# A change to a kernel

A Trainium2 kernel in Tile. Each change is traced through the code before it is run; then its result is given, and at the end why.

## The inputs

From the reference program:

~~~python
D_MODEL = 1024
BATCH = 1
SEQ = 256
DEPTH = 2
N_MIXERS = 2
N_RG_LAYERS = (DEPTH + 1) // 2
N_NSA_LAYERS = DEPTH // 2
RMS_EPS = 1e-6
D_FF = 4 * D_MODEL
D_RNN = D_MODEL
RG_BLOCKS = 4
RG_BLOCK_W = D_RNN // RG_BLOCKS
CONV_W = 4
RG_C = 8.0
N_HEADS = 16
HEAD_DIM = D_MODEL // N_HEADS
N_KV_GROUPS = 4
HEADS_PER_GROUP = N_HEADS // N_KV_GROUPS
CMP_LEN = 32
CMP_STRIDE = 16
CMP_RATIO = CMP_LEN // CMP_STRIDE
SLC_LEN = 64
N_SELECT = 16
WINDOW = 512
Q_BLOCK = 128
Q_COLS = N_HEADS * HEAD_DIM
KV_COLS = N_KV_GROUPS * HEAD_DIM
GATE_COLS = 3 * N_HEADS
NSA_IN_COLS = Q_COLS + 6 * KV_COLS + GATE_COLS
ALIBI_MAX = 8.0
NEG_INF = -1e30
FORCE_BONUS = 1e4
kernel_name = 'hybrid_rglru_nsa_trunk'
~~~

The reference program's inputs, by name, type and shape:

~~~text
x: float32 [1, 256, 1024]
norm_mix: float32 [2, 1024]
norm_ffn: float32 [2, 1024]
norm_final: float32 [1024]
rg_w_in: float32 [1, 1024, 2048]
rg_conv_w: float32 [1, 4, 1024]
rg_conv_b: float32 [1, 1024]
rg_w_a: float32 [1, 4, 256, 256]
rg_b_a: float32 [1, 1024]
rg_w_x: float32 [1, 4, 256, 256]
rg_b_x: float32 [1, 1024]
rg_lambda: float32 [1, 1024]
rg_w_out: float32 [1, 1024, 1024]
nsa_w_in: float32 [1, 1024, 2608]
nsa_b_gate: float32 [1, 48]
nsa_pe_k: float32 [1, 32, 64]
nsa_pe_v: float32 [1, 32, 64]
nsa_w1_k: float32 [1, 2048, 64]
nsa_w2_k: float32 [1, 64, 64]
nsa_w1_v: float32 [1, 2048, 64]
nsa_w2_v: float32 [1, 64, 64]
nsa_w_out: float32 [1, 1024, 1024]
mlp_w_up: float32 [2, 1024, 4096]
mlp_w_down: float32 [2, 4096, 1024]
~~~

## The kernel

This version passes the check below.

~~~python
from contextlib import ExitStack
import numpy as np
import concourse.bass as bass
import concourse.tile as tile
from concourse import mybir
from concourse._compat import with_exitstack
F32 = mybir.dt.float32
F32R = mybir.dt.float32r
AF = mybir.ActivationFunctionType
OP = mybir.AluOpType
AX = mybir.AxisListType
PSUM = bass.MemoryType.PSUM
P = 128
S = 256
D = 1024
KC = D // P
NF = 32
NH = 16
NEG = -1e30
EPS = 1e-6
NVCOL = 560
NB = 15
NCP = 16
V_GM, V_GF, V_GL = 0, 16, 32
V_CW, V_CB, V_BA, V_BX, V_LAM = 40, 72, 80, 88, 96
V_PEK, V_PEV, V_BG = 104, 120, 136
V_N = 184
C_ID, C_D0, C_D1, C_DC, C_MC, C_BM, C_QS, C_SL = 0, 128, 256, 512, 544, 576, 584, 592
C_N = 608
def weight_pieces():
    order = []
    for m in range(4):
        order.append(("in", 8 + m))
    order.append(("gate", 0))
    order += [("in", 12), ("in", 13), ("gate", 1), ("in", 14), ("in", 15), ("gate", 2),
              ("in", 0), ("in", 1), ("gate", 3)]
    order += [("in", m) for m in range(2, 8)]
    order += [("out", m) for m in range(8)]
    order += mlp_pieces(0)
    order += [("ck", 0), ("ck", 1), ("cv", 0), ("cv", 1), ("ks", 0), ("kw", 0), ("w1k", 0)]
    order += [("v", i) for i in range(4)]
    order += [("w1v", 0)]
    order += [("q", m) for m in range(4)]
    order += [("ks", 1), ("kw", 1)]
    order += [("q", m) for m in range(4, 8)]
    order += [("o0", m) for m in range(4)]
    order += [("o1", m) for m in range(4)]
    order += mlp_pieces(1)
    return order
def mlp_pieces(i):
    return [("up%d" % i, m) for m in range(NF)] + [("dn%d" % i, m * 4 + j) for m in range(8) for j in range(4)]
def piece_cols(name):
    return 2 * NVCOL if name == "v" else 1024
@with_exitstack
def trunk_kernel(ctx: ExitStack, tc: tile.TileContext, x_in, vec_in, const_in, w2_in, wts, out):
    nc = tc.nc
    ctx.enter_context(tc.manual_schedule())
    pe, dve, act, pool = nc.tensor, nc.vector, nc.scalar, nc.gpsimd
    consts = ctx.enter_context(tc.tile_pool(name="consts", bufs=1))
    xpool = ctx.enter_context(tc.tile_pool(name="xres", bufs=1))
    hpool = ctx.enter_context(tc.tile_pool(name="hsplit", bufs=1))
    raw = ctx.enter_context(tc.tile_pool(name="raw", bufs=5))
    wsp = ctx.enter_context(tc.tile_pool(name="wsplit", bufs=7))
    spool = ctx.enter_context(tc.tile_pool(name="stats", bufs=1))
    order = weight_pieces()
    offs = np.concatenate([[0], np.cumsum([P * piece_cols(n) for n, _ in order])]).tolist()
    state = {"dma": 0, "split": 0, "get": 0}
    raws, ready = {}, {}
    WMAX = 2 * NVCOL
    def issue():
        i = state["dma"]
        if i >= len(order):
            return
        n = piece_cols(order[i][0])
        t = raw.tile([P, WMAX], F32, name="raw", tag="raw")
        nc.sync.dma_start(t[:, :n], wts[offs[i]:offs[i + 1]].rearrange("(p n) -> p n", p=P))
        raws[i] = t
        state["dma"] += 1
    def split(lo_eng=None):
        i = state["split"]
        if i >= len(order):
            return
        while state["dma"] <= min(i + 4, len(order) - 1):
            issue()
        n = piece_cols(order[i][0])
        r = raws.pop(i)
        hi = wsp.tile([P, WMAX], F32R, name="whi", tag="whi")
        lo = wsp.tile([P, WMAX], F32R, name="wlo", tag="wlo")
        act.copy(hi[:, :n], r[:, :n])
        (lo_eng or dve).tensor_tensor(lo[:, :n], r[:, :n], hi[:, :n].bitcast(F32), op=OP.subtract)
        ready[i] = (hi, lo)
        state["split"] += 1
    def get(name, idx):
        i = state["get"]
        assert order[i] == (name, idx), (order[i], name, idx)
        state["get"] += 1
        return ready.pop(i)
    def mm3(ps, wh, wl, xh, xl, start, stop):
        pe.matmul(ps, wh, xh, start=start, stop=False)
        pe.matmul(ps, wh, xl, start=False, stop=False)
        pe.matmul(ps, wl, xh, start=False, stop=stop)
    vec = consts.tile([P, V_N], F32, name="vec")
    nc.scalar.dma_start(vec, vec_in)
    xt = xpool.tile([P, KC, S], F32, name="xt")
    nc.scalar.dma_start(xt, x_in)
    cst = consts.tile([P, C_N], F32, name="cst")
    nc.gpsimd.dma_start(cst, const_in)
    w2raw = consts.tile([64, 192], F32, name="w2raw")
    nc.gpsimd.dma_start(w2raw, w2_in)
    ones = consts.tile([P, P], F32, name="ones")
    pool.memset(ones, 1.0)
    epst = consts.tile([P, 1], F32, name="epst")
    pool.memset(epst, EPS)
    hh = hpool.tile([P, KC, S], F32R, name="hh")
    hl = hpool.tile([P, KC, S], F32R, name="hl")
    acc = spool.tile([P, S], F32, name="acc")
    rstd = spool.tile([P, S + 2], F32, name="rstd")
    def chunk_stats(m):
        if m == 0:
            pool.tensor_tensor(acc, xt[:, 0], xt[:, 0], op=OP.mult)
        else:
            sq = spool.tile([P, S], F32, name="sq", tag="sq", bufs=2)
            pool.tensor_tensor(sq, xt[:, m], xt[:, m], op=OP.mult)
            pool.tensor_tensor(acc, acc, sq, op=OP.add)
    def chunk_h(m, gcol):
        g = vec[:, gcol + m:gcol + m + 1]
        act.activation(hh[:, m], xt[:, m], AF.Identity, scale=g)
        dve.scalar_tensor_tensor(hl[:, m], xt[:, m], g, hh[:, m].bitcast(F32), op0=OP.mult, op1=OP.subtract)
    def stats_mm(ps, natural=False):
        pe.matmul(ps[:, :S], ones, acc, start=True, stop=True)
        if natural:
            for i in range(2):
                pe.matmul(ps[:, S + i:S + i + 1], acc[:, i * P:(i + 1) * P], ones[:, 0:1], start=True, stop=True)
    def stats_fin(ps, natural=False):
        n = S + 2 if natural else S
        act.activation(rstd[:, :n], ps[:, :n], AF.Sqrt, bias=epst, scale=1.0 / D)
        dve.reciprocal(rstd[:, :n], rstd[:, :n])
    rs = rstd[:, :S]
    def proj(z, name, idx, kk=None, after_first=None):
        wh, wl = get(name, idx)
        for k in range(KC):
            w = slice(k * P, (k + 1) * P)
            mm3(z, wh[:, w], wl[:, w], hh[:, k], hl[:, k], k == 0, k == KC - 1)
    def residual(z, m):
        dve.tensor_tensor(xt[:, m], xt[:, m], z, op=OP.add)
    for _ in range(4):
        issue()
    for k in range(KC):
        chunk_stats(k)
        chunk_h(k, V_GM)
        if k == 1:
            split()
    for _ in range(4):
        split()
    with ExitStack() as ph:
        rg = ph.enter_context(tc.tile_pool(name="rg", bufs=1))
        tmp = ph.enter_context(tc.tile_pool(name="rgtmp", bufs=2))
        zps = ph.enter_context(tc.tile_pool(name="rgz", bufs=6, space=PSUM))
        sps = ph.enter_context(tc.tile_pool(name="rgs", bufs=1, space=PSUM))
        lam = vec[:, V_LAM:V_LAM + 8]
        sp = rg.tile([P, 8], F32, name="sp")
        nsp = rg.tile([P, 8], F32, name="nsp")
        e8 = rg.tile([P, 8], F32, name="e8")
        s8 = rg.tile([P, 8], F32, name="s8")
        s2 = rg.tile([P, 8], F32, name="s2")
        ac = rg.tile([P, 8], F32, name="ac")
        dve.scalar_tensor_tensor(e8, lam, -1.0, lam, op0=OP.mult, op1=OP.max)
        act.activation(e8, e8, AF.Exp, scale=-1.0)
        dve.tensor_scalar(s8, e8, 2.0, None, op0=OP.add)
        dve.reciprocal(s8, s8)
        dve.tensor_tensor(s8, s8, e8, op=OP.mult)
        dve.tensor_tensor(s2, s8, s8, op=OP.mult)
        NT = 9
        dve.tensor_scalar(ac, s2, 1.0 / (2 * NT + 1), 1.0 / (2 * NT - 1), op0=OP.mult, op1=OP.add)
        for j in range(NT - 2, -1, -1):
            dve.tensor_tensor(ac, ac, s2, op=OP.mult)
            dve.tensor_scalar(ac, ac, 1.0 / (2 * j + 1), None, op0=OP.add)
        dve.tensor_tensor(ac, ac, s8, op=OP.mult)
        dve.tensor_scalar(sp, lam, -1.0, 0.0, op0=OP.mult, op1=OP.max)
        dve.scalar_tensor_tensor(sp, ac, 2.0, sp, op0=OP.mult, op1=OP.add)
        dve.tensor_scalar(nsp, sp, -8.0, None, op0=OP.mult)
        dve.tensor_scalar(sp, sp, 8.0, None, op0=OP.mult)
        st = sps.tile([P, 512], F32, name="st", tag="st")
        r_t, i_t, t_t, a_t, y_t = ({} for _ in range(5))
        xb, xbh, xbl = {}, {}, {}
        def rtile(d, key, name, bufs=8, dt=F32):
            d[key] = rg.tile([P, S], dt, name=name, tag=name, bufs=bufs)
            return d[key]
        def xb_chunk(m):
            z = zps.tile([P, S], F32, name="z", tag="z")
            proj(z, "in", 8 + m)
            if m == 0:
                stats_mm(st)
                stats_fin(st)
            split()
            xp = tmp.tile([P, S + 3], F32, name="xp", tag="xp")
            pool.memset(xp[:, :3], 0.0)
            dve.tensor_tensor(xp[:, 3:], z, rs, op=OP.mult)
            c = rtile(xb, m, "xb", bufs=4)
            cw = lambda i: vec[:, V_CW + i * 8 + m:V_CW + i * 8 + m + 1]
            act.activation(c, xp[:, 3:], AF.Identity, bias=vec[:, V_CB + m:V_CB + m + 1], scale=cw(3))
            for i in range(3):
                dve.scalar_tensor_tensor(c, xp[:, i:i + S], cw(i), c, op0=OP.mult, op1=OP.add)
            hi, lo = rtile(xbh, m, "xbh", dt=F32R), rtile(xbl, m, "xbl", dt=F32R)
            act.copy(hi, c)
            dve.tensor_tensor(lo, c, hi.bitcast(F32), op=OP.subtract)
        def gate_block(b):
            wh, wl = get("gate", b)
            for mo in range(2):
                m = 2 * b + mo
                for which in range(2):
                    z = zps.tile([P, S], F32, name="z", tag="z")
                    for k in range(2):
                        o = ((which * 2 + mo) * 2 + k) * P
                        mm3(z, wh[:, o:o + P], wl[:, o:o + P], xbh[2 * b + k], xbl[2 * b + k], k == 0, k == 1)
                    if which == 0:
                        act.activation(rtile(r_t, m, "r", bufs=8), z, AF.Sigmoid, bias=vec[:, V_BA + m:V_BA + m + 1])
                    else:
                        act.activation(rtile(i_t, m, "i"), z, AF.Sigmoid, bias=vec[:, V_BX + m:V_BX + m + 1])
                pool.tensor_tensor(i_t[m], i_t[m], xb[m], op=OP.mult)
                act.activation(rtile(t_t, m, "t"), r_t[m], AF.Tanh, scale=sp[:, m:m + 1])
            split()
        def lru_exp(ms):
            for m in ms:
                a_t[m] = r_t[m]
                act.activation(a_t[m], r_t[m], AF.Exp, scale=nsp[:, m:m + 1])
            for m in ms:
                a2 = tmp.tile([P, S], F32, name="a2", tag="a2")
                act.activation(a2, a_t[m], AF.Square)
                dve.scalar_tensor_tensor(t_t[m], a2, 1.0, t_t[m], op0=OP.add, op1=OP.mult)
        def lru_scan(ms):
            for m in ms:
                act.activation(t_t[m], t_t[m], AF.Sqrt)
            for m in ms:
                dve.tensor_tensor(i_t[m], i_t[m], t_t[m], op=OP.mult)
                dve.tensor_tensor_scan(t_t[m], a_t[m], i_t[m], 0.0, op0=OP.mult, op1=OP.add)
        def y_chunk(m):
            z = zps.tile([P, S], F32, name="z", tag="z")
            proj(z, "in", m)
            split()
            dve.tensor_tensor(rtile(y_t, m, "y"), z, rs, op=OP.mult)
        ph_, pl_ = {}, {}
        def y_gelu(ms):
            for m in ms:
                act.activation(y_t[m], y_t[m], AF.Gelu_apprx_tanh)
            for m in ms:
                pool.tensor_tensor(y_t[m], y_t[m], t_t[m], op=OP.mult)
                hi, lo = rtile(ph_, m, "xbh", dt=F32R), rtile(pl_, m, "xbl", dt=F32R)
                act.copy(hi, y_t[m])
                dve.tensor_tensor(lo, y_t[m], hi.bitcast(F32), op=OP.subtract)
        for m in range(4):
            xb_chunk(m)
        gate_block(0)
        xb_chunk(4)
        xb_chunk(5)
        gate_block(1)
        xb_chunk(6)
        xb_chunk(7)
        gate_block(2)
        y_chunk(0)
        y_chunk(1)
        gate_block(3)
        lru_exp(range(8))
        y_chunk(2)
        lru_scan(range(8))
        for m in range(3, 8):
            y_chunk(m)
            if m == 4:
                y_gelu(range(0, 4))
        y_gelu(range(4, 8))
        for m in range(8):
            z = zps.tile([P, S], F32, name="z", tag="z")
            wh, wl = get("out", m)
            for k in range(KC):
                w = slice(k * P, (k + 1) * P)
                mm3(z, wh[:, w], wl[:, w], ph_[k], pl_[k], k == 0, k == KC - 1)
            split()
            residual(z, m)
            chunk_h(m, V_GF)
            chunk_stats(m)
    def mlp(layer, epilogue):
        with ExitStack() as ph:
            up = ph.enter_context(tc.tile_pool(name="up%d" % layer, bufs=1))
            tmp = ph.enter_context(tc.tile_pool(name="mtmp%d" % layer, bufs=2))
            zps = ph.enter_context(tc.tile_pool(name="mz%d" % layer, bufs=6, space=PSUM))
            sps = ph.enter_context(tc.tile_pool(name="ms%d" % layer, bufs=1, space=PSUM))
            uh = [up.tile([P, S], F32R, name="uh", tag="uh", bufs=NF) for _ in range(NF)]
            ul = [up.tile([P, S], F32R, name="ul", tag="ul", bufs=NF) for _ in range(NF)]
            st = sps.tile([P, 512], F32, name="st", tag="st")
            for m in range(NF):
                z = zps.tile([P, S], F32, name="z", tag="z")
                proj(z, "up%d" % layer, m)
                if m == 0:
                    stats_mm(st)
                    stats_fin(st)
                split()
                t = tmp.tile([P, S], F32, name="t", tag="t")
                dve.scalar_tensor_tensor(t, z, 0.0, rs, op0=OP.max, op1=OP.mult)
                u = tmp.tile([P, S], F32, name="u", tag="u")
                act.activation(u, t, AF.Square)
                act.activation(uh[m], t, AF.Square)
                dve.tensor_tensor(ul[m], u, uh[m].bitcast(F32), op=OP.subtract)
            for m in range(8):
                z = zps.tile([P, S], F32, name="z", tag="z")
                for j in range(4):
                    wh, wl = get("dn%d" % layer, m * 4 + j)
                    for k in range(8):
                        w = slice(k * P, (k + 1) * P)
                        mm3(z, wh[:, w], wl[:, w], uh[j * 8 + k], ul[j * 8 + k],
                            j == 0 and k == 0, j == 3 and k == 7)
                    split()
                residual(z, m)
                epilogue(m)
    def to_mix(m):
        chunk_h(m, V_GM + 8)
        chunk_stats(m)
    mlp(0, to_mix)
    with ExitStack() as ph:
        at = ph.enter_context(tc.tile_pool(name="at", bufs=1))
        fps = ph.enter_context(tc.tile_pool(name="fz", bufs=2, space=PSUM))
        kh = at.tile([P, 4, 2 * S + NCP], F32R, name="kh")
        kl = at.tile([P, 4, 2 * S + NCP], F32R, name="kl")
        pool.memset(kl.bitcast(F32), 0.0)
        vh = at.tile([P, 2, 2, S], F32R, name="vh")
        vl = at.tile([P, 2, 2, S], F32R, name="vl")
        gts = at.tile([P, 2, NH, 3], F32, name="gts")
        bdh = [at.tile([P, 512], F32R, name="bdh%d" % p) for p in range(2)]
        bdl = [at.tile([P, 512], F32R, name="bdl%d" % p) for p in range(2)]
        identf = cst[:, C_ID:C_ID + P]
        idr = at.tile([P, P], F32R, name="idr")
        dmr = at.tile([P, P + S], F32R, name="dmr")
        act.copy(idr, identf)
        act.copy(dmr, cst[:, C_D0:C_D0 + P + S])
        sa = [None] * 8
        sb = [None] * 8
        def qchunk(c, z):
            t = at.tile([P, S], F32, name="qt", tag="t", bufs=2)
            dve.scalar_tensor_tensor(t, z, cst[:, C_QS + c:C_QS + c + 1], rs, op0=OP.mult, op1=OP.mult)
            a = sa[c] = at.tile([P, S], F32R, name="sa", tag="sa", bufs=6)
            b = sb[c] = at.tile([P, S], F32R, name="sb", tag="sb", bufs=6)
            act.copy(a[:64], t[:64])
            act.copy(b[64:], t[64:])
            dve.tensor_tensor(a[64:], t[:64], a[:64].bitcast(F32), op=OP.subtract)
            dve.tensor_tensor(b[:64], t[64:], b[64:].bitcast(F32), op=OP.subtract)
        def kchunk(gp, br, z):
            t = at.tile([P, S], F32, name="kt", tag="t", bufs=2)
            dve.tensor_tensor(t, z, rs, op=OP.mult)
            cs = slice(br * S, (br + 1) * S)
            for hf in range(2):
                own, oth = slice(hf * 64, hf * 64 + 64), slice(64 - hf * 64, 128 - hf * 64)
                g = gp * 2 + hf
                act.copy(kh[own, g, cs], t[own])
                act.copy(kh[oth, g, cs], t[own])
                dve.tensor_tensor(kl[own, g, cs], t[own], kh[own, g, cs].bitcast(F32), op=OP.subtract)
        with ExitStack() as pre:
            ct = pre.enter_context(tc.tile_pool(name="ct", bufs=1))
            pps = pre.enter_context(tc.tile_pool(name="pre_ps", bufs=1, space=PSUM))
            st = pps.tile([P, 512], F32, name="st", tag="m", bufs=2)
            ZW = 62
            def compress_z(zf, gp, z):
                for hf in range(2):
                    g = gp * 2 + hf
                    own = slice(hf * 64, hf * 64 + 64)
                    dst = zf[:, g * NB:(g + 1) * NB].rearrange("p n l -> p (n l)")
                    dve.tensor_tensor(dst[:64], z[own, :240], rs[own, :240], op=OP.mult)
                    dve.tensor_tensor(dst[64:], z[own, 16:], rs[own, 16:], op=OP.mult)
            def compress_split(which, zf):
                pecol = V_PEK if which == 0 else V_PEV
                pool.tensor_copy(zf[:, 60], vec[:, pecol:pecol + 16])
                pool.memset(zf[:, 61], 0.0)
                zh = ct.tile([P, ZW, 16], F32R, name="zh", tag="zh%d" % which)
                zl = ct.tile([P, ZW, 16], F32R, name="zl", tag="zl%d" % which)
                act.copy(zh, zf)
                dve.tensor_tensor(zl, zf, zh.bitcast(F32), op=OP.subtract)
                return zh, zl
            def compress_mm(which, zh, zl):
                wh, wl = get("w1k" if which == 0 else "w1v", 0)
                hp = pps.tile([64, 512], F32, name="hp", tag="m", bufs=2)
                for l in range(16):
                    w = slice(l * 64, (l + 1) * 64)
                    mm3(hp[:, :ZW], wh[:, w], wl[:, w], zh[:, :, l], zl[:, :, l], l == 0, l == 15)
                split()
                cb = ct.tile([64, 2], F32, name="cb", tag="cb%d" % which)
                dve.tensor_copy(cb, hp[:, 60:62])
                hid = ct.tile([64, 4, NCP], F32, name="hid", tag="hid%d" % which)
                pool.memset(hid, 0.0)
                act.activation(hid[:, :, :NB], hp[:, :60].rearrange("p (g n) -> p g n", g=4),
                               AF.Gelu_apprx_tanh, bias=cb[:, 0:1])
                return hid
            w2h = ct.tile([64, 192], F32R, name="w2h")
            w2l = ct.tile([64, 192], F32R, name="w2l")
            act.copy(w2h, w2raw)
            dve.tensor_tensor(w2l, w2raw, w2h.bitcast(F32), op=OP.subtract)
            def kc_out(hid):
                h_h = ct.tile([64, 4 * NCP], F32R, name="hkh")
                h_l = ct.tile([64, 4 * NCP], F32R, name="hkl")
                hf_ = hid.rearrange("p g n -> p (g n)")
                act.copy(h_h, hf_)
                dve.tensor_tensor(h_l, hf_, h_h.bitcast(F32), op=OP.subtract)
                o = pps.tile([P, 4 * NCP], F32, name="kco", tag="m", bufs=2)
                mm3(o, w2h[:, :P], w2l[:, :P], h_h, h_l, True, True)
                o4 = o.rearrange("p (g n) -> p g n", g=4)
                act.copy(kh[:, :, 2 * S:], o4)
                for hf in range(2):
                    own = slice(hf * 64, hf * 64 + 64)
                    dve.tensor_tensor(kl[own, hf::2, 2 * S:], o4[own, hf::2],
                                      kh[own, hf::2, 2 * S:].bitcast(F32), op=OP.subtract)
            def vc_out(hid):
                rep = ct.tile([64, 4, 4, NCP], F32R, name="hvh")
                repl = ct.tile([64, 4, 4, NCP], F32R, name="hvl")
                hb = hid[:, :, None, :].to_broadcast([64, 4, 4, NCP])
                for g in range(4):
                    hb = hid[:, g, None, :].to_broadcast([64, 4, NCP])
                    act.copy(rep[:, g], hb)
                    dve.tensor_tensor(repl[:, g], hb, rep[:, g].bitcast(F32), op=OP.subtract)
                for p in range(2):
                    lh = rep[:, 2 * p:2 * p + 2].rearrange("p g c n -> p (g c n)")
                    ll = repl[:, 2 * p:2 * p + 2].rearrange("p g c n -> p (g c n)")
                    o = pps.tile([P, 64], F32, name="vco", tag="m", bufs=2)
                    mm3(o, lh, ll, w2h[:, P:], w2l[:, P:], True, True)
                    bd = ct.tile([P, 8, 64], F32, name="bd", tag="bd")
                    dve.tensor_tensor(bd, o[:, None, :].to_broadcast([P, 8, 64]),
                                      cst[:, C_BM:C_BM + 8, None].to_broadcast([P, 8, 64]), op=OP.mult)
                    bf = bd.rearrange("p j e -> p (j e)")
                    act.copy(bdh[p], bf)
                    dve.tensor_tensor(bdl[p], bf, bdh[p].bitcast(F32), op=OP.subtract)
            zks = []
            for i, nm in enumerate(("ck", "cv")):
                zf = ct.tile([P, ZW, 16], F32, name="zf", tag="zf")
                for gp in range(2):
                    z = fps.tile([P, S], F32, name="z", tag="z")
                    proj(z, nm, gp)
                    if i == 0 and gp == 0:
                        stats_mm(st, True)
                        stats_fin(st, True)
                    split()
                    compress_z(zf, gp, z)
                zks.append(compress_split(i, zf))
            zk, zv = zks
            for br, nm in enumerate(("ks", "kw")):
                z = fps.tile([P, S], F32, name="z", tag="z")
                proj(z, nm, 0)
                split()
                kchunk(0, br, z)
            hid_k = compress_mm(0, *zk)
            vz = [[pps.tile([P, 512], F32, name="vz", tag="vz%d%d" % (h, b)) for b in range(2)] for h in range(2)]
            for i in range(4):
                wh, wl = get("v", i)
                for kk in range(2):
                    k = 2 * i + kk
                    for h in range(2):
                        ts_ = slice(h * P, (h + 1) * P)
                        for b, (c0, n) in enumerate(((0, S + 48), (S + 48, S))):
                            ws = slice(kk * NVCOL + c0, kk * NVCOL + c0 + n)
                            ps = vz[h][b][:, :n]
                            pe.matmul(ps, hh[:, k, ts_], wh[:, ws], start=(k == 0), stop=False)
                            pe.matmul(ps, hh[:, k, ts_], wl[:, ws], start=False, stop=False)
                            pe.matmul(ps, hl[:, k, ts_], wh[:, ws], start=False, stop=(k == KC - 1))
                split()
                if i == 0:
                    kc_out(hid_k)
            for h in range(2):
                rc = rstd[:, S + h:S + h + 1]
                dve.scalar_tensor_tensor(gts[:, h].rearrange("p a b -> p (a b)"), vz[h][0][:, S:S + 48], rc,
                                         vec[:, V_BG:V_BG + 48], op0=OP.mult, op1=OP.add)
                for b in range(2):
                    act.activation(vh[:, h, b], vz[h][b][:, :S], AF.Identity, scale=rc)
                    dve.scalar_tensor_tensor(vl[:, h, b], vz[h][b][:, :S], rc, vh[:, h, b].bitcast(F32),
                                             op0=OP.mult, op1=OP.subtract)
            gflat = gts.rearrange("p h a b -> p (h a b)")
            hid_v = compress_mm(1, *zv)
            act.activation(gflat, gflat, AF.Sigmoid)
            for c in range(4):
                z = fps.tile([P, S], F32, name="z", tag="z")
                proj(z, "q", c)
                if c == 0:
                    vc_out(hid_v)
                split()
                qchunk(c, z)
        at2 = ph.enter_context(tc.tile_pool(name="at2", bufs=1))
        s0p = ph.enter_context(tc.tile_pool(name="s0p", bufs=1, space=PSUM))
        s1p = ph.enter_context(tc.tile_pool(name="s1p", bufs=1, space=PSUM))
        app = ph.enter_context(tc.tile_pool(name="app", bufs=1, space=PSUM))
        oh = [at2.tile([P, S], F32R, name="oh", tag="oh", bufs=8) for _ in range(8)]
        ol = [at2.tile([P, S], F32R, name="ol", tag="ol", bufs=8) for _ in range(8)]
        pch, pcl = [None, None], [None, None]
        heads = [(p, c, hf) for p in range(2) for c in range(4) for hf in range(2)]
        pt_, pth_, ptl_ = {}, {}, {}
        def cmp_softmax(p):
            sc = app.tile([P, 8, 2, NCP], F32, name="sc", tag="ct")
            for c in range(4):
                for hf in range(2):
                    x = (sb if hf else sa)[4 * p + c]
                    g = 2 * p + hf
                    for qc in range(2):
                        o = sc[:, hf * 4 + c, qc]
                        qs = slice(qc * P, (qc + 1) * P)
                        pe.matmul(o, x[:, qs], kh[:, g, 2 * S:], start=True, stop=False)
                        pe.matmul(o, x[:, qs], kl[:, g, 2 * S:], start=False, stop=True)
            s = at2.tile([P, 8, 2, NCP], F32, name="cs", tag="cs", bufs=1)
            dc = cst[:, None, C_DC:C_DC + 32].to_broadcast([P, 8, 32])
            mc = cst[:, None, C_MC:C_MC + 32].to_broadcast([P, 8, 32])
            sl = cst[:, C_SL + 8 * p:C_SL + 8 * p + 8, None].to_broadcast([P, 8, 32])
            f3 = lambda t: t.rearrange("p j q n -> p j (q n)")
            f2 = lambda t: t.rearrange("p j q n -> p (j q) n")
            dve.tensor_tensor(f3(s), f3(sc), dc, op=OP.add)
            mx = at2.tile([P, 16], F32, name="cmx", tag="cmx", bufs=1)
            dve.tensor_reduce(mx, f2(s), axis=AX.X, op=OP.max)
            dve.tensor_tensor(f2(s), f2(s), mx[:, :, None].to_broadcast([P, 16, NCP]), op=OP.subtract)
            dve.tensor_tensor(f3(s), f3(s), sl, op=OP.mult)
            act.activation(f3(s), f3(s), AF.Exp)
            dve.tensor_tensor(f3(s), f3(s), mc, op=OP.mult)
            dve.tensor_reduce(mx, f2(s), axis=AX.X, op=OP.add)
            dve.tensor_scalar(mx, mx, 1e-30, None, op0=OP.max)
            dve.reciprocal(mx, mx)
            for g in range(2):
                h0 = (2 * p + g) * 4
                dve.tensor_tensor(mx[:, g * 8:(g + 1) * 8].rearrange("p (c q) -> p c q", c=4),
                                  mx[:, g * 8:(g + 1) * 8].rearrange("p (c q) -> p c q", c=4),
                                  gts[:, :, h0:h0 + 4, 0].rearrange("p q c -> p c q"), op=OP.mult)
            sq_ = at2.tile([P, 2, 8, NCP], F32, name="cs2", tag="cs2", bufs=1)
            for qc in range(2):
                dve.tensor_tensor(sq_[:, qc], s[:, :, qc],
                                  mx.rearrange("p (j q) -> p j q", q=2)[:, :, qc, None].to_broadcast([P, 8, NCP]),
                                  op=OP.mult)
            return sq_
        def cmp_transpose(p, sq_):
            ct_ = app.tile([P, S], F32, name="ctp", tag="ct")
            for qc in range(2):
                pe.transpose(ct_[:, qc * P:(qc + 1) * P], sq_[:, qc].rearrange("p j n -> p (j n)"), identf)
            pch[p] = at2.tile([P, S], F32R, name="pch", tag="pch", bufs=1)
            pcl[p] = at2.tile([P, S], F32R, name="pcl", tag="pcl", bufs=1)
            act.copy(pch[p], ct_)
            dve.tensor_tensor(pcl[p], ct_, pch[p].bitcast(F32), op=OP.subtract)
        def scores(s):
            p, c, hf = heads[s]
            g = 2 * p + hf
            h = g * 4 + c
            slope = float(2.0 ** (-8.0 * (h + 1) / 16))
            x = (sb if hf else sa)[4 * p + c]
            mx = at2.tile([P, 8], F32, name="mx", tag="mx", bufs=2)
            sm = at2.tile([P, 8], F32, name="sm", tag="sm", bufs=2)
            pt = at2.tile([P, 6 * P], F32, name="pt", tag="pt", bufs=2)
            pt_[s] = (pt, sm, h)
            for qc in range(2):
                nk = (qc + 1) * P
                sp_ = (s1p if qc else s0p).tile([P, 2, nk], F32, name="s%d" % qc, tag="s")
                qs = slice(qc * P, (qc + 1) * P)
                krow = lambda t, r: t[r, g, :2 * S].rearrange("p (b k) -> p b k", b=2)[:, :, :nk]
                dm = dmr[:, qc * P:qc * P + nk]
                pe.matmul(sp_, x[:, qs], krow(kh, slice(0, P)), start=True, stop=False)
                pe.matmul(sp_, x[:, qs], krow(kl, slice(0, P)), start=False, stop=False)
                pe.matmul(sp_, idr, dm[:, None, :].to_broadcast([P, 2, nk]), start=False, stop=True)
                mq = mx[:, 2 * qc:2 * qc + 2]
                dve.tensor_reduce(mq, sp_, axis=AX.X, op=OP.max)
                dve.tensor_scalar(mq, mq, -slope, None, op0=OP.mult)
                for b in range(2):
                    o = (qc * 2 * P) + b * nk
                    act.activation(pt[:, o:o + nk], sp_[:, b], AF.Exp, bias=mx[:, 2 * qc + b:2 * qc + b + 1],
                                   scale=slope, accum_out=sm[:, 2 * qc + b:2 * qc + b + 1])
        def rescale(s):
            pt, sm, h = pt_[s]
            dve.tensor_scalar(sm[:, :4], sm[:, :4], 1e-30, None, op0=OP.max)
            dve.reciprocal(sm[:, :4], sm[:, :4])
            s2_ = sm[:, :4].rearrange("p (q b) -> p q b", q=2)
            dve.tensor_tensor(s2_, s2_, gts[:, :, h, 1:3], op=OP.mult)
            for qc in range(2):
                nk = (qc + 1) * P
                v = pt[:, qc * 2 * P:qc * 2 * P + 2 * nk].rearrange("p (b k) -> p b k", b=2)
                pool.tensor_tensor(v, v, sm[:, 2 * qc:2 * qc + 2, None].to_broadcast([P, 2, nk]), op=OP.mult)
        def transposes(s):
            pt, _, _ = pt_.pop(s)
            pth_[s], ptl_[s] = [], []
            for b in range(2):
                tp = app.tile([P, 3 * P], F32, name="tp", tag="tp%d" % b)
                for i, o in enumerate((b * P, 2 * P + b * S, 2 * P + b * S + P)):
                    pe.transpose(tp[:, i * P:(i + 1) * P], pt[:, o:o + P], identf)
                hi = at2.tile([P, 3 * P], F32R, name="pth", tag="pth", bufs=4)
                lo = at2.tile([P, 3 * P], F32R, name="ptl", tag="ptl", bufs=4)
                act.copy(hi, tp)
                dve.tensor_tensor(lo, tp, hi.bitcast(F32), op=OP.subtract)
                pth_[s].append(hi)
                ptl_[s].append(lo)
        def pv(s):
            p, c, hf = heads[s]
            g = 2 * p + hf
            j = hf * 4 + c
            cc = 4 * p + c
            o = app.tile([64, S], F32, name="o", tag="o")
            b64 = slice(j * 64, (j + 1) * 64)
            mm3(o, bdh[p][:, b64], bdl[p][:, b64], pch[p], pcl[p], True, False)
            gs = slice(g * 64, (g + 1) * 64)
            for b in range(2):
                hi, lo = pth_[s][b], ptl_[s][b]
                mm3(o, vh[:, 0, b, gs], vl[:, 0, b, gs], hi[:, :S], lo[:, :S], False, False)
                mm3(o[:, P:], vh[:, 1, b, gs], vl[:, 1, b, gs], hi[:, S:], lo[:, S:], False, b == 1)
            own = slice(hf * 64, hf * 64 + 64)
            act.copy(oh[cc][own], o)
            dve.tensor_tensor(ol[cc][own], o, oh[cc][own].bitcast(F32), op=OP.subtract)
        fillers = []
        def add_proj(name, idx, done):
            box = {}
            def part(i):
                def run():
                    if i == 0:
                        box["w"] = get(name, idx)
                        box["z"] = fps.tile([P, S], F32, name="z", tag="z")
                    wh, wl = box["w"]
                    for k in (2 * i, 2 * i + 1):
                        w = slice(k * P, (k + 1) * P)
                        mm3(box["z"], wh[:, w], wl[:, w], hh[:, k], hl[:, k], k == 0, k == KC - 1)
                    if i == 3:
                        split()
                        done(box["z"])
                return run
            fillers.extend(part(i) for i in range(4))
        for br, nm in enumerate(("ks", "kw")):
            add_proj(nm, 1, lambda z, br=br: kchunk(1, br, z))
        for c in range(4, 8):
            add_proj("q", c, lambda z, c=c: qchunk(c, z))
        obox = {}
        def out_part(half, m, done):
            def part(i):
                def run():
                    key = (half, m // 2)
                    if key not in obox:
                        obox[key] = get("o%d" % half, m // 2)
                    if i == 0:
                        obox["z"] = fps.tile([P, S], F32, name="z", tag="z")
                    wh, wl = obox[key]
                    for kk in (2 * i, 2 * i + 1):
                        o = (m % 2) * 512 + kk * P
                        k = half * 4 + kk
                        mm3(obox["z"], wh[:, o:o + P], wl[:, o:o + P], oh[k], ol[k], kk == 0, kk == 3)
                    if i == 1:
                        if m % 2:
                            split()
                        done(obox["z"])
                return run
            return [part(0), part(1)]
        late = []
        for m in range(8):
            late += out_part(0, m, lambda z, m=m: residual(z, m))
        def fill(n):
            for _ in range(n):
                if fillers:
                    fillers.pop(0)()
        sqs = {}
        sqs[0] = cmp_softmax(0)
        quota = {**{s: 3 for s in range(8)}, **{s: 2 for s in range(10, 18)}}
        for s in range(19):
            if s < 16:
                scores(s)
            nf = quota.get(s, 0)
            if s == 10:
                fillers += late
            fill((nf + 1) // 2)
            if s == 0:
                cmp_transpose(0, sqs[0])
            if s == 8:
                sqs[1] = cmp_softmax(1)
            if 1 <= s <= 16:
                transposes(s - 1)
            fill(nf // 2)
            if s == 9:
                cmp_transpose(1, sqs[1])
            if 2 <= s <= 17:
                pv(s - 2)
            if s < 16:
                rescale(s)
        fill(99)
        for m in range(8):
            for f in out_part(1, m, lambda z, m=m: residual(z, m)):
                f()
            chunk_h(m, V_GF + 8)
            chunk_stats(m)
    fin = ctx.enter_context(tc.tile_pool(name="fin", bufs=1))
    xg = fin.tile([P, KC, S], F32, name="xg")
    def to_final(m):
        chunk_stats(m)
        act.activation(xg[:, m], xt[:, m], AF.Identity, scale=vec[:, V_GL + m:V_GL + m + 1])
    mlp(1, to_final)
    fp = ctx.enter_context(tc.tile_pool(name="finps", bufs=1, space=PSUM))
    st = fp.tile([P, 512], F32, name="st")
    stats_mm(st)
    stats_fin(st)
    for m in range(KC):
        (pool if m in (2, 5) else dve).tensor_tensor(xg[:, m], xg[:, m], rs, op=OP.mult)
        (nc.sync if m % 2 else nc.scalar).dma_start(out[:, m], xg[:, m])
def _chunk(w, m):
    return w[:, m * P:(m + 1) * P].reshape(-1, P, P).transpose(1, 0, 2).reshape(P, -1)
def _arrange(inp):
    f = {k: np.asarray(v) for k, v in inp.items()}
    x = f["x"][0]
    xT = np.ascontiguousarray(x.reshape(S, KC, P).transpose(2, 1, 0))
    cols = lambda v: v.reshape(-1, P).T
    dup = lambda a: np.concatenate([a, a], axis=0)
    pe2 = lambda a: np.concatenate([a[:16].T, a[16:].T], axis=0)
    vec = np.concatenate([
        cols(f["norm_mix"][0]), cols(f["norm_mix"][1]), cols(f["norm_ffn"][0]), cols(f["norm_ffn"][1]),
        cols(f["norm_final"]),
        *[cols(f["rg_conv_w"][0, i]) for i in range(4)],
        cols(f["rg_conv_b"][0]), cols(f["rg_b_a"][0]), cols(f["rg_b_x"][0]), cols(f["rg_lambda"][0]),
        pe2(f["nsa_pe_k"][0]), pe2(f["nsa_pe_v"][0]),
        np.broadcast_to(f["nsa_b_gate"][0], (P, 48)),
    ], axis=1)
    w2 = np.concatenate([f["nsa_w2_k"][0], f["nsa_w2_k"][0], f["nsa_w2_v"][0]], axis=1)
    win = f["nsa_w_in"][0]
    perm = []
    for p in range(2):
        for c in range(4):
            for hf in range(2):
                h = (2 * p + hf) * 4 + c
                perm += list(range(h * 64, (h + 1) * 64))
    wq = win[:, perm]
    kv = lambda i: win[:, D + i * S:D + (i + 1) * S]
    wv = np.concatenate([kv(3), win[:, D + 6 * S:], kv(5)], axis=1).reshape(KC, P, NVCOL)
    wo = f["nsa_w_out"][0][perm]
    w1 = {"w1k": f["nsa_w1_k"][0], "w1v": f["nsa_w1_v"][0]}
    def piece(name, i):
        if name == "in":
            return _chunk(f["rg_w_in"][0], i)
        if name == "gate":
            ws = [f["rg_w_a"][0, i], f["rg_w_x"][0, i]]
            return np.concatenate([_chunk(w, m) for w in ws for m in range(2)], axis=1)
        if name == "out":
            return _chunk(f["rg_w_out"][0], i)
        if name[:2] == "up":
            return _chunk(f["mlp_w_up"][int(name[2])], i)
        if name[:2] == "dn":
            w = f["mlp_w_down"][int(name[2])]
            return _chunk(w[(i % 4) * D:(i % 4 + 1) * D], i // 4)
        if name in ("ck", "cv", "ks", "kw"):
            return _chunk(kv({"ck": 0, "cv": 1, "ks": 2, "kw": 4}[name]), i)
        if name == "v":
            return wv[2 * i:2 * i + 2].transpose(1, 0, 2).reshape(P, -1)
        if name in w1:
            w = w1[name].reshape(2, 16, 64, 64)
            return w.transpose(0, 2, 1, 3).reshape(P, -1)
        if name == "q":
            return _chunk(wq, i)
        half = int(name[1])
        w = wo[half * 512:(half + 1) * 512]
        return np.concatenate([_chunk(w, 2 * i), _chunk(w, 2 * i + 1)], axis=1)
    wts = np.concatenate([np.ascontiguousarray(piece(n, i)).reshape(-1) for n, i in weight_pieces()])
    h = np.arange(1, NH + 1, dtype=np.float64)
    slope = 2.0 ** (-8.0 * h / NH)
    q = np.arange(P)[:, None]
    k = np.arange(S)[None, :]
    d0 = np.where(k[:, :P] <= q, -(q - k[:, :P]), NEG)
    d1 = np.where(k <= q + P, -(q + P - k), NEG)
    n = np.arange(NCP)[None, :]
    dc, mc = [], []
    for qc in range(2):
        d = q + qc * P - (16 * n + 31)
        ok = (d >= 0) & (n < NB)
        dc.append(np.where(ok, -d, NEG))
        mc.append(np.where(ok, 1.0, 0.0))
    bm = np.where(np.arange(P)[:, None] // NCP == np.arange(8)[None, :], 1.0, 0.0)
    qs = np.zeros((P, 8))
    sl = np.zeros((P, 16))
    for p in range(2):
        for c in range(4):
            for hf in range(2):
                hd = (2 * p + hf) * 4 + c
                qs[hf * 64:(hf + 1) * 64, 4 * p + c] = 0.125 / slope[hd]
                sl[:, 8 * p + hf * 4 + c] = slope[hd]
    cst = np.concatenate([np.eye(P), d0, d1, *dc, *mc, bm, qs, sl], axis=1).astype(np.float32)
    return [xT, np.ascontiguousarray(vec), cst, np.ascontiguousarray(w2), wts]
def kernel(**inputs):
    import concourse.bacc as _bacc
    from concourse.bass_utils import run_bass_kernel_spmd as _run
    nc = _bacc.Bacc("TRN2", target_bir_lowering=False, num_devices=1)
    arrays, args = {}, []
    for i, a in enumerate(_arrange(inputs)):
        arrays["in_%d_dram" % i] = a
        args.append(nc.dram_tensor("in_%d_dram" % i, a.shape, mybir.dt.from_np(a.dtype), kind="ExternalInput").ap())
    args.append(nc.dram_tensor("out_0_dram", (P, KC, S), F32, kind="ExternalOutput").ap())
    with tile.TileContext(nc) as tc:
        trunk_kernel(tc, *args)
    r = _run(nc, [arrays], core_ids=[0])
    got = r.results[0]["out_0_dram"]
    return np.ascontiguousarray(got.transpose(2, 1, 0).reshape(1, S, D))
~~~

## The check

Each version is built for the chip and then run in the instruction-level simulator with its race detector on. The run must end, and the outputs must be finite and agree with the reference within bounds. A version can fail by a data race, a semaphore race, a deadlock, NaN or inf, wrong values, a read of memory that it has not written, or a refusal by the build. The simulator fills memory that was never written with NaN and refuses most reads of bytes that still belong to an earlier tile. Tile gives a tile its slot at its first write; tiles of one tag take their slots in the order in which the code first writes them, while other ready work may be reordered; a deadlock over slots is found when the kernel is built.

## Change 1, to the kernel above

~~~diff
--- before.py
+++ after.py
@@ -29,12 +29,10 @@
 C_N = 608
 def weight_pieces():
     order = []
-    for m in range(4):
-        order.append(("in", 8 + m))
-    order.append(("gate", 0))
-    order += [("in", 12), ("in", 13), ("gate", 1), ("in", 14), ("in", 15), ("gate", 2),
-              ("in", 0), ("in", 1), ("gate", 3)]
-    order += [("in", m) for m in range(2, 8)]
+    order += [("in", 8 + m) for m in range(5)]
+    order += [("gate", 0), ("in", 13), ("in", 14), ("gate", 1), ("in", 15), ("in", 0), ("gate", 2),
+              ("in", 1), ("in", 2), ("gate", 3)]
+    order += [("in", m) for m in range(3, 8)]
     order += [("out", m) for m in range(8)]
     order += mlp_pieces(0)
     order += [("ck", 0), ("ck", 1), ("cv", 0), ("cv", 1), ("ks", 0), ("kw", 0), ("w1k", 0)]
@@ -64,7 +62,7 @@
     spool = ctx.enter_context(tc.tile_pool(name="stats", bufs=1))
     order = weight_pieces()
     offs = np.concatenate([[0], np.cumsum([P * piece_cols(n) for n, _ in order])]).tolist()
-    state = {"dma": 0, "split": 0, "get": 0}
+    state = {"dma": 0, "split": 0, "lo": 0, "get": 0}
     raws, ready = {}, {}
     WMAX = 2 * NVCOL
     def issue():
@@ -76,24 +74,42 @@
         nc.sync.dma_start(t[:, :n], wts[offs[i]:offs[i + 1]].rearrange("(p n) -> p n", p=P))
         raws[i] = t
         state["dma"] += 1
-    def split(lo_eng=None):
+    def split_hi():
         i = state["split"]
         if i >= len(order):
             return
         while state["dma"] <= min(i + 4, len(order) - 1):
             issue()
         n = piece_cols(order[i][0])
-        r = raws.pop(i)
         hi = wsp.tile([P, WMAX], F32R, name="whi", tag="whi")
         lo = wsp.tile([P, WMAX], F32R, name="wlo", tag="wlo")
-        act.copy(hi[:, :n], r[:, :n])
-        (lo_eng or dve).tensor_tensor(lo[:, :n], r[:, :n], hi[:, :n].bitcast(F32), op=OP.subtract)
+        act.copy(hi[:, :n], raws[i][:, :n])
         ready[i] = (hi, lo)
         state["split"] += 1
+    def split_lo(eng=None):
+        i = state["lo"]
+        if i >= state["split"]:
+            return
+        n = piece_cols(order[i][0])
+        hi, lo = ready[i]
+        (eng or dve).tensor_tensor(lo[:, :n], raws.pop(i)[:, :n], hi[:, :n].bitcast(F32), op=OP.subtract)
+        state["lo"] += 1
+    deferred = []
+    def later(fn):
+        deferred.append(fn)
+    def flush():
+        todo, deferred[:] = deferred[:], []
+        for fn in todo:
+            fn()
+    def tick(eng=None):
+        split_lo(eng)
+        flush()
+        split_hi()
     def get(name, idx):
         i = state["get"]
         assert order[i] == (name, idx), (order[i], name, idx)
         state["get"] += 1
+        assert state["lo"] > i
         return ready.pop(i)
     def mm3(ps, wh, wl, xh, xl, start, stop):
         pe.matmul(ps, wh, xh, start=start, stop=False)
@@ -145,13 +161,16 @@
         dve.tensor_tensor(xt[:, m], xt[:, m], z, op=OP.add)
     for _ in range(4):
         issue()
+    split_hi()
     for k in range(KC):
         chunk_stats(k)
         chunk_h(k, V_GM)
         if k == 1:
-            split()
+            split_lo()
+    split_hi()
     for _ in range(4):
-        split()
+        split_hi()
+        split_lo()
     with ExitStack() as ph:
         rg = ph.enter_context(tc.tile_pool(name="rg", bufs=1))
         tmp = ph.enter_context(tc.tile_pool(name="rgtmp", bufs=2))
@@ -192,18 +211,20 @@
             if m == 0:
                 stats_mm(st)
                 stats_fin(st)
-            split()
+            tick(pool if m % 2 else None)
             xp = tmp.tile([P, S + 3], F32, name="xp", tag="xp")
             pool.memset(xp[:, :3], 0.0)
             dve.tensor_tensor(xp[:, 3:], z, rs, op=OP.mult)
             c = rtile(xb, m, "xb", bufs=4)
             cw = lambda i: vec[:, V_CW + i * 8 + m:V_CW + i * 8 + m + 1]
             act.activation(c, xp[:, 3:], AF.Identity, bias=vec[:, V_CB + m:V_CB + m + 1], scale=cw(3))
-            for i in range(3):
-                dve.scalar_tensor_tensor(c, xp[:, i:i + S], cw(i), c, op0=OP.mult, op1=OP.add)
-            hi, lo = rtile(xbh, m, "xbh", dt=F32R), rtile(xbl, m, "xbl", dt=F32R)
-            act.copy(hi, c)
-            dve.tensor_tensor(lo, c, hi.bitcast(F32), op=OP.subtract)
+            def conv():
+                for i in range(3):
+                    dve.scalar_tensor_tensor(c, xp[:, i:i + S], cw(i), c, op0=OP.mult, op1=OP.add)
+                hi, lo = rtile(xbh, m, "xbh", dt=F32R), rtile(xbl, m, "xbl", dt=F32R)
+                dve.tensor_copy(hi, c)
+                dve.tensor_tensor(lo, c, hi.bitcast(F32), op=OP.subtract)
+            later(conv)
         def gate_block(b):
             wh, wl = get("gate", b)
             for mo in range(2):
@@ -219,62 +240,63 @@
                         act.activation(rtile(i_t, m, "i"), z, AF.Sigmoid, bias=vec[:, V_BX + m:V_BX + m + 1])
                 pool.tensor_tensor(i_t[m], i_t[m], xb[m], op=OP.mult)
                 act.activation(rtile(t_t, m, "t"), r_t[m], AF.Tanh, scale=sp[:, m:m + 1])
-            split()
+            tick(pool)
         def lru_exp(ms):
             for m in ms:
                 a_t[m] = r_t[m]
                 act.activation(a_t[m], r_t[m], AF.Exp, scale=nsp[:, m:m + 1])
-            for m in ms:
                 a2 = tmp.tile([P, S], F32, name="a2", tag="a2")
-                act.activation(a2, a_t[m], AF.Square)
+                pool.tensor_tensor(a2, a_t[m], a_t[m], op=OP.mult)
                 dve.scalar_tensor_tensor(t_t[m], a2, 1.0, t_t[m], op0=OP.add, op1=OP.mult)
         def lru_scan(ms):
             for m in ms:
                 act.activation(t_t[m], t_t[m], AF.Sqrt)
-            for m in ms:
                 dve.tensor_tensor(i_t[m], i_t[m], t_t[m], op=OP.mult)
                 dve.tensor_tensor_scan(t_t[m], a_t[m], i_t[m], 0.0, op0=OP.mult, op1=OP.add)
-        def y_chunk(m):
+        def y_chunk(m, eng=None):
             z = zps.tile([P, S], F32, name="z", tag="z")
             proj(z, "in", m)
-            split()
+            tick(eng)
             dve.tensor_tensor(rtile(y_t, m, "y"), z, rs, op=OP.mult)
         ph_, pl_ = {}, {}
         def y_gelu(ms):
             for m in ms:
                 act.activation(y_t[m], y_t[m], AF.Gelu_apprx_tanh)
-            for m in ms:
-                pool.tensor_tensor(y_t[m], y_t[m], t_t[m], op=OP.mult)
+                dve.tensor_tensor(y_t[m], y_t[m], t_t[m], op=OP.mult)
                 hi, lo = rtile(ph_, m, "xbh", dt=F32R), rtile(pl_, m, "xbl", dt=F32R)
-                act.copy(hi, y_t[m])
+                dve.tensor_copy(hi, y_t[m])
                 dve.tensor_tensor(lo, y_t[m], hi.bitcast(F32), op=OP.subtract)
-        for m in range(4):
+        for m in range(5):
             xb_chunk(m)
         gate_block(0)
-        xb_chunk(4)
         xb_chunk(5)
+        xb_chunk(6)
         gate_block(1)
-        xb_chunk(6)
+        lru_exp(range(0, 4))
         xb_chunk(7)
+        lru_scan(range(0, 4))
+        y_chunk(0)
         gate_block(2)
-        y_chunk(0)
         y_chunk(1)
+        y_chunk(2, pool)
         gate_block(3)
-        lru_exp(range(8))
-        y_chunk(2)
-        lru_scan(range(8))
-        for m in range(3, 8):
-            y_chunk(m)
-            if m == 4:
-                y_gelu(range(0, 4))
-        y_gelu(range(4, 8))
+        lru_exp(range(4, 8))
+        y_chunk(3)
+        lru_scan(range(4, 8))
+        y_chunk(4, pool)
+        y_gelu(range(0, 4))
+        y_chunk(5)
+        y_chunk(6)
+        y_gelu(range(4, 6))
+        y_chunk(7)
+        y_gelu(range(6, 8))
         for m in range(8):
             z = zps.tile([P, S], F32, name="z", tag="z")
             wh, wl = get("out", m)
             for k in range(KC):
                 w = slice(k * P, (k + 1) * P)
                 mm3(z, wh[:, w], wl[:, w], ph_[k], pl_[k], k == 0, k == KC - 1)
-            split()
+            tick()
             residual(z, m)
             chunk_h(m, V_GF)
             chunk_stats(m)
@@ -293,13 +315,13 @@
                 if m == 0:
                     stats_mm(st)
                     stats_fin(st)
-                split()
+                tick()
                 t = tmp.tile([P, S], F32, name="t", tag="t")
                 dve.scalar_tensor_tensor(t, z, 0.0, rs, op0=OP.max, op1=OP.mult)
                 u = tmp.tile([P, S], F32, name="u", tag="u")
                 act.activation(u, t, AF.Square)
                 act.activation(uh[m], t, AF.Square)
-                dve.tensor_tensor(ul[m], u, uh[m].bitcast(F32), op=OP.subtract)
+                later(lambda u=u, m=m: dve.tensor_tensor(ul[m], u, uh[m].bitcast(F32), op=OP.subtract))
             for m in range(8):
                 z = zps.tile([P, S], F32, name="z", tag="z")
                 for j in range(4):
@@ -308,7 +330,7 @@
                         w = slice(k * P, (k + 1) * P)
                         mm3(z, wh[:, w], wl[:, w], uh[j * 8 + k], ul[j * 8 + k],
                             j == 0 and k == 0, j == 3 and k == 7)
-                    split()
+                    tick()
                 residual(z, m)
                 epilogue(m)
     def to_mix(m):
@@ -379,7 +401,7 @@
                 for l in range(16):
                     w = slice(l * 64, (l + 1) * 64)
                     mm3(hp[:, :ZW], wh[:, w], wl[:, w], zh[:, :, l], zl[:, :, l], l == 0, l == 15)
-                split()
+                tick()
                 cb = ct.tile([64, 2], F32, name="cb", tag="cb%d" % which)
                 dve.tensor_copy(cb, hp[:, 60:62])
                 hid = ct.tile([64, 4, NCP], F32, name="hid", tag="hid%d" % which)
@@ -433,14 +455,14 @@
                     if i == 0 and gp == 0:
                         stats_mm(st, True)
                         stats_fin(st, True)
-                    split()
+                    tick()
                     compress_z(zf, gp, z)
                 zks.append(compress_split(i, zf))
             zk, zv = zks
             for br, nm in enumerate(("ks", "kw")):
                 z = fps.tile([P, S], F32, name="z", tag="z")
                 proj(z, nm, 0)
-                split()
+                tick()
                 kchunk(0, br, z)
             hid_k = compress_mm(0, *zk)
             vz = [[pps.tile([P, 512], F32, name="vz", tag="vz%d%d" % (h, b)) for b in range(2)] for h in range(2)]
@@ -456,7 +478,7 @@
                             pe.matmul(ps, hh[:, k, ts_], wh[:, ws], start=(k == 0), stop=False)
                             pe.matmul(ps, hh[:, k, ts_], wl[:, ws], start=False, stop=False)
                             pe.matmul(ps, hl[:, k, ts_], wh[:, ws], start=False, stop=(k == KC - 1))
-                split()
+                tick()
                 if i == 0:
                     kc_out(hid_k)
             for h in range(2):
@@ -475,7 +497,7 @@
                 proj(z, "q", c)
                 if c == 0:
                     vc_out(hid_v)
-                split()
+                tick()
                 qchunk(c, z)
         at2 = ph.enter_context(tc.tile_pool(name="at2", bufs=1))
         s0p = ph.enter_context(tc.tile_pool(name="s0p", bufs=1, space=PSUM))
@@ -610,7 +632,7 @@
                         w = slice(k * P, (k + 1) * P)
                         mm3(box["z"], wh[:, w], wl[:, w], hh[:, k], hl[:, k], k == 0, k == KC - 1)
                     if i == 3:
-                        split()
+                        tick()
                         done(box["z"])
                 return run
             fillers.extend(part(i) for i in range(4))
@@ -634,7 +656,7 @@
                         mm3(obox["z"], wh[:, o:o + P], wl[:, o:o + P], oh[k], ol[k], kk == 0, kk == 3)
                     if i == 1:
                         if m % 2:
-                            split()
+                            tick()
                         done(obox["z"])
                 return run
             return [part(0), part(1)]
~~~

### Trace

1. The hunks, in order:
- `weight_pieces`: five `in` pieces now precede gate 0, and later pieces move.
- `state` gains `lo`. `split` becomes `split_hi`, `split_lo` and `tick`, with a `deferred` list. Touches tags raw (5), whi (7), wlo (7).
- `get` asserts `state["lo"] > i`.
- Prologue: `split_hi` runs one piece ahead of `split_lo`.
- `xb_chunk`: some lo splits move to Pool, and the taps and xbh/xbl are deferred through `later(conv)`. Tags xp (2), xb (4), xbh and xbl (8).
- `gate_block`: `tick(pool)`.
- `lru_exp`, `lru_scan`, `y_gelu`: loops fused and operations moved between Act, Pool and DVE.
- Phase order: `for m in range(5)` before `gate_block(0)`; chunks 5 and 6 before `gate_block(1)`.
- MLP: the ul subtraction is deferred.
- The remaining hunks replace `split()` by `tick()`.

2. Does the weight order match the gets? Code order is in 8..12, gate 0, in 13, in 14, gate 1, in 15, in 0, gate 2, in 1, in 2, gate 3, in 3..7. The list reads the same. The order assertion holds.

3. Is each lo ready at `get`? Prologue hi calls: 1 + 1 + 4 = 6, pieces 0..5. Lo calls: 1 + 4 = 5, pieces 0..4. At get 0, lo is 5. Each piece is followed by one tick, so at get i lo is 5 + i until it stops at the list end, always above i. For o0 and o1 the get falls on even m and the tick on odd m, still one per piece. The assertion holds.

4. Do whi and wlo fit? Tick 0 creates hi(6), giving pieces 0..6 in seven slots. Tick 1 creates hi(7), which needs piece 0's slot, whose last matmuls were in chunk 0. Closed by program order.

5. Does raw fit in five slots? `split_hi` for piece 2 issues raw(6), needing raw(1)'s slot, while lo(1) is the next statement. The DMA sits on sync. Lo(1) is on DVE and needs hi(1) on Act, already issued from a loaded raw(1). Nothing behind the sync DMA is needed for lo(1), so sync waits and moves on. In steady state, tick 0 does lo(5) first and then issues raw(10) into raw(5)'s slot. No cycle.

6. Are the deferred convolutions done before their readers? `tick` in chunk m+1 flushes conv m. Chunk 4's tick flushes conv 3, so xbh 0..3 exist before gate 0. Gate 1 needs 2 and 3. Gate 2 needs 4 and 5; conv 5 flushes in chunk 6. Gate 3 needs 6 and 7; conv 7 flushes in `y_chunk(0)`. Every `conv` closes over its own call's `c`, `xp` and `m`. xp(m+2) is written after the flush of conv m+1, so two slots suffice.

7. Does xb fit? The line is unchanged: `c = rtile(xb, m, "xb", bufs=4)`. Its first write is `act.activation(c, xp[:, 3:], AF.Identity, ...)`. Chunks 0..3 take slots 0..3. Chunk 4 now runs before `gate_block(0)` and needs slot 0, held by xb[0].

8. Who reads xb[0] last? Conv 0 reads it, and then `pool.tensor_tensor(i_t[m], i_t[m], xb[m], op=OP.mult)` with m = 0 inside `gate_block(0)`. Slot 0 is free only after that Pool instruction. It reads i_t[0], written by `act.activation(rtile(i_t, m, "i"), z, AF.Sigmoid, ...)`, also in gate 0.

9. Can that sigmoid run before chunk 4's activation? Both are on Act. The kernel enters `tc.manual_schedule()`, and the activation for c(4) is written first. The Trainium skill's PSUM page describes the ScalarE queue as strict FIFO. With written order kept on each engine, the c(4) activation waits for the Pool multiply, the multiply waits for the sigmoid, and the sigmoid stands behind the c(4) activation. That is a cycle.

10. Could the printed order be relaxed? The gate 0 work has no data dependence on c(4): its weights are piece 5 and its operands are xbh 0 and 1. A free reordering could therefore place it ahead. The manual schedule argues against that. The passing code is instructive at s = 9: `cmp_transpose(1)` writes pch[1] into a one-slot tag before `pv(7)` reads pch[0]. There the waiting copy is on Act and the last readers are PE matmuls whose inputs come from earlier Act work, so per-engine order suffices. That case does not require reordering within Act, unlike step 9.

11. Is chunk 4 the only case? Chunk 6 precedes `gate_block(1)` and needs xb[2]'s slot, whose last reader is the gate 1 Pool multiply behind an Act sigmoid. The same cycle arises again. Chunk 5 needs xb[1], read in gate 0, and chunk 7 needs xb[3], read in gate 1; both are earlier. Before the change chunk 4 followed gate 0 and chunk 6 followed gate 1, so four slots were exact.

12. Other moves. `dve.tensor_copy(hi, c)` is SBUF to an F32R tile, rounding as Act did. Pool subtracts and squares use SBUF only, so no PSUM access falls to Pool. `lru_exp(range(0, 4))` runs after gates 0 and 1 filled r and t for 0..3. `lru_exp(range(4, 8))` follows gate 3. Each a2 is consumed within its iteration, so two slots serve.

13. y_gelu reuses xbh and xbl slots 0..7 after all the gates that read them. y_gelu(4, 6) follows y_chunk(5), and y_gelu(6, 8) follows y_chunk(7). All ph_ entries exist before the out loop.

14. MLP: ul[m] is written by the next tick, before u's slot is reused two trips later. ul[31] is flushed in the first down tick, after j = 0, which reads ul[0..7]. It is first read at j = 3. Closed.

15. Weighing: values, legality and the other tags hold. The xb tag needs a fifth live tile before gate 0 can release the first, and the release stands behind the waiting write on Act. The slot cycle would be met when the kernel is built. The remaining doubt is whether Act work can be reordered around it.

Verdict before the run: it deadlocks (chance of passing: 9 in 100).

### Result

The version deadlocked.

~~~text
DeadlockException: Deadlock detected!
Tile raw_480 (needed by I-481, InstDMACopy from kernel.py::74) is waiting for a slot of tag 'raw' (without tag= or offset=, a tile's tag is its name) of pool 'raw' (bufs=5); all of that tag's slots are held by raw_248, raw_291, raw_334, raw_377, raw_420.
Tile xb_428 (needed by I-429, InstActivation from kernel.py::220) is waiting for a slot of tag 'xb' (without tag= or offset=, a tile's tag is its name) of pool 'rg' (bufs=4); all of that tag's slots are held by xb_256, xb_299, xb_342, xb_385.
Tile z_564 (needed by I-565, InstMatmult from kernel.py::115) is waiting for a slot of tag 'z' (without tag= or offset=, a tile's tag is its name) of pool 'rgz' (bufs=6); all of that tag's slots are held by z_430, z_439, z_451, z_460, z_485, z_521.
If the tiles on a line above must be live at the same time, raise bufs= for their tag or give some of them another tag.
  line 801, in kernel: with tile.TileContext(nc) as tc:
~~~

## Why change 1 failed

Another version passed the same check. Against the failing version:

~~~diff
--- before.py
+++ after.py
@@ -215,7 +215,7 @@
             xp = tmp.tile([P, S + 3], F32, name="xp", tag="xp")
             pool.memset(xp[:, :3], 0.0)
             dve.tensor_tensor(xp[:, 3:], z, rs, op=OP.mult)
-            c = rtile(xb, m, "xb", bufs=4)
+            c = rtile(xb, m, "xb", bufs=6)
             cw = lambda i: vec[:, V_CW + i * 8 + m:V_CW + i * 8 + m + 1]
             act.activation(c, xp[:, 3:], AF.Identity, bias=vec[:, V_CB + m:V_CB + m + 1], scale=cw(3))
             def conv():
~~~

The tag `xb` runs out of slots. `c = rtile(xb, m, "xb", bufs=4)` gives four, and the reordered phase runs `for m in range(5): xb_chunk(m)` before `gate_block(0)`. The fifth tile's first write is the Act activation into `c`, I-429 for xb_428; xb_256, xb_299, xb_342 and xb_385 hold all slots.

The last reader of xb[0] is `pool.tensor_tensor(i_t[m], i_t[m], xb[m], op=OP.mult)` in `gate_block(0)`. It needs the Sigmoid into `i_t`, which stands behind I-429 on Act. The rule is that a waiting first write holds back later work of its engine under `tc.manual_schedule()`. That is read from the code and fits the message, which states only the slot waits.

The other lines follow. raw_480 needs raw_248's slot, likely freed by the `tick(pool)` subtraction in gate 0, behind that multiply on Pool. Likely z_430, z_439, z_451 and z_460 are gate 0's four outputs, awaiting the blocked Sigmoids.

The hunk with `bufs=6` cures it. The peak is five live tiles: 0 to 4 before gate 0, then 2 to 6 before `gate_block(1)`. Five slots would suffice by this count (not run).

On a chip. The build stops while the instructions are being ordered, so no program exists and nothing reaches a chip.

The trace in hindsight. The forecast was right, by the right cause. Step 9 decided it, after steps 7 and 8: the fifth `c` waits for a Pool multiply fed by a Sigmoid behind it on Act. One sentence of step 6 is too general: "`tick` in chunk m+1 flushes conv m" does not hold for m = 4 and m = 6, which the ticks of `gate_block(0)` and `gate_block(1)` flush. Conv 7 is flushed in `y_chunk(0)`, as the step says. Every flush still precedes its reader, so nothing turned on it. Step 9 cites the engine's FIFO, while the build's kept order rests on `manual_schedule()`. Step 10 left open whether Act work might be moved ahead; the deadlock settles that it was not. Step 11's second shortage, chunk 6 needing xb[2] before gate 1, never came to be reported; the passing version keeps that order and six slots cover it. Step 5's raw count stands: raw_480 waits only as a consequence.

To carry over. When producer chunks are moved ahead of the block that last reads their tiles, recount the live tiles of each tag at each first write, and see whether the release depends on work queued behind that write on its own engine.
